# A change to a kernel

A Trainium2 kernel in raw Bass. Each change is traced through the code before it is run; then its result is given, and at the end why.

## The inputs

From the reference program:

~~~python
D_MODEL = 1024
BATCH = 1
SEQ = 256
DEPTH = 2
DEC_BATCH = 8
DEC_SEQ = 1
PAST_LEN = 256
PAGE_SIZE = 128
N_A_LAYERS = DEPTH // 2
N_B_LAYERS = DEPTH - N_A_LAYERS
N_DENSE = (DEPTH + 1) // 2
N_MOE = DEPTH // 2
GLA_HEADS = 4
GLA_KEY_DIM = D_MODEL // 2
GLA_VAL_DIM = D_MODEL
GLA_DK = GLA_KEY_DIM // GLA_HEADS
GLA_DV = GLA_VAL_DIM // GLA_HEADS
GLA_GATE_RANK = 16
GLA_GATE_NORM = 16.0
GLA_CHUNK = 64
GLA_IN_DIM = 2 * GLA_KEY_DIM + 2 * GLA_VAL_DIM + GLA_GATE_RANK
SB_HEADS = 16
SB_HEAD_DIM = D_MODEL // SB_HEADS
SB_QBLOCK = 128
SB_BIAS_INIT = -7.0
D_FF = 2816
N_EXPERTS = 8
TOP_K = 2
D_FF_EXPERT = 3584
EPS = 1e-6
kernel_name = "yoco_gla_stickbreaking_adaln_decoder_step"
~~~

The reference program's inputs, by name, type and shape:

~~~text
x_prompt: float32 [1, 256, 1024]
x_sample: float32 [8, 1, 1024]
cache_k: float32 [20, 128, 16, 64]
cache_v: float32 [20, 128, 16, 64]
state_gla: float32 [1, 8, 4, 128, 256]
page_table: int32 [8, 2]
c_prompt: float32 [1, 1024]
c_sample: float32 [8, 1024]
ada_w: float32 [2, 1024, 6144]
ada_b: float32 [2, 6144]
norm_mix: float32 [2, 1024]
norm_ffn: float32 [2, 1024]
gla_w_in: float32 [1, 1024, 3088]
gla_w_gate2: float32 [1, 16, 512]
gla_b_gate: float32 [1, 512]
gla_norm: float32 [1, 256]
gla_w_out: float32 [1, 1024, 1024]
kv_norm: float32 [1024]
kv_ada_w: float32 [1024, 2048]
kv_ada_b: float32 [2048]
kv_w: float32 [1024, 2048]
sb_w_q: float32 [1, 1024, 1024]
sb_b: float32 [1, 16]
sb_w_out: float32 [1, 1024, 1024]
ffn_w_gate_up: float32 [1, 1024, 5632]
ffn_w_down: float32 [1, 2816, 1024]
moe_w_router: float32 [1, 1024, 8]
moe_b_router: float32 [1, 8]
moe_w_gate_up: float32 [1, 8, 1024, 7168]
moe_w_down: float32 [1, 8, 3584, 1024]
final_norm: float32 [1024]
final_ada_w: float32 [1024, 2048]
final_ada_b: float32 [2048]
~~~

## The kernel

This version passes the check below. Parts that the changes do not touch are left out, as marked.

~~~python
from contextlib import ExitStack
import concourse.bass as bass
from concourse import mybir
ALU = mybir.AluOpType
ACT = mybir.ActivationFunctionType
AX = mybir.AxisListType
F32 = mybir.dt.float32
F32R = mybir.dt.float32r
U32 = mybir.dt.uint32
I32 = mybir.dt.int32
P = 128
D = 1024
KC = D // P
TP = 256
NB = 8
T = TP + NB
# ... lines 17 to 21 left out
GH, DK, DV, C = 4, 128, 256, 64
NCH = TP // C
HALF = C // 2
GR = 16
SH, SD = 16, 64
PAGES = 2
FF, FE, NE = 2816, 3584, 8
# ... lines 29 to 34 stand in the diff
AHEAD = UNITS - 1
CAP = 128
SCATTER_AT, ADD_AT, PUT_AT = 4, 8, 32
TILE = 4096
MIX0, FFN0, KV, MIX1, FFN1, FINAL = range(6)
IN_GLA, IN_GLA_OUT, IN_FFN, IN_KV, IN_Q, IN_SB_OUT = range(6)
# ... lines 41 to 51 left out
STREAM = ([("ada", i) for i in range(4)] + [("gla_in", i) for i in range(6)] + [("ada", i) for i in range(4, 20)]
# ... lines 53 to 57 left out
BASE = len(STREAM)
PER_E = 21
WORK = 13 * 1024 + 96
SPLIT = [t for t in STREAM if t[0] not in ("k_cache", "v_cache")]
UNIT_AT = {t: 4 * n for n, t in enumerate(SPLIT)}
LATE = {UNIT_AT[t] + m for t in (("ada", 20), ("sb_out", 0)) for m in range(AHEAD)}
NU = 4 * len(SPLIT)
BLOCKS = ([("gla_in", i) for i in range(24)] + [("gla_out", i) for i in range(8)] + [("ffn_up", i) for i in range(44)]
# ... lines 66 to 68 left out
BY_ACT = ("gla_in", "kv", "sb_q")
def build(nc, A, O, cap=CAP):
    y_prompt, y_sample, k_prompt, v_prompt, gla_prompt, k_sample, v_sample, gla_sample = O
    ctx = ExitStack()
    with ctx:
# ... lines 74 to 87 left out
        ea = sb("ea", [P, GH, NB])
# ... lines 89 to 91 left out
        sb_bias = sb("sb_bias", [P, SH])
# ... lines 93 to 95 left out
        after = sb("after", [P, P])
        before = sb("before", [P, P])
        not_before = sb("not_before", [P, P])
        upto = sb("upto", [C, C])
        sel_to = sb("sel_to", [SH, NB, NB])
# ... lines 101 to 105 left out
        pb = [psum[:, i * 512:(i + 1) * 512] for i in range(8)]
# ... lines 107 to 115 left out
        def piece(at, shape, work=work):
            n = 1
            for s in shape[1:]:
                n *= s
            v = work[0:shape[0], at:at + n]
            if len(shape) == 3:
                v = v.rearrange("p (a b) -> p a b", a=shape[1])
            if len(shape) == 4:
                v = v.rearrange("p (a b c) -> p a b c", a=shape[1], b=shape[2])
            return v, at + n
        crow, at = piece(0, [NC9, D])
        csilu, at = piece(at, [NC9, D])
        at = 0
        la, at = piece(at, [P, GH, T])
        orstd = la
        t_abs, at = piece(at, [P, GH, T])
# ... lines 132 to 138 stand in the diff
        ko, at = piece(at, [P, 16, HALF])
        qe, at = piece(at, [P, GH, TP])
        dec, at = piece(at, [P, 16])
        w_gate2, _ = piece(at, [GR, GH * DK])
        wr, _ = piece(at + GH * DK, [P, KC, GR])
        vs_tok, _ = piece(at, [NB, D])
        st, at = piece(at, [C, 16, C])
        rT, _ = piece(at, [GR, T])
        vtok = []
        for i in range(2):
            v, at = piece(at, [C, D])
            vtok.append(v)
        ktok, at = piece(at, [C, 2 * GH * DK])
        state = []
        for i in range(2):
            v, at = piece(at, [P, GH, DV])
            state.append(v)
        assert at <= WORK, at
# ... lines 157 to 159 left out
        act_lo = st_sb(stage, "act_lo", [P, FFC, T], F32R)
        silu_a = st_sb(stage, "silu_a", [P, 2, T])
        act32 = st_sb(stage, "act32", [P, 2, T])
        stage.close()
        stage = ExitStack()
        kvq = st_sb(stage, "kvq", [P, 24, T])
# ... lines 166 to 173 stand in the diff
        os_row, at = piece(at, [SH, D], work3)
        qs_tok, at = piece(at, [NB, D], work3)
        os_tok = qs_tok
        assert at <= WORK, at
        stages.close()
        stage = ExitStack()
# ... lines 180 to 214 left out
        S = {}
        def named(*names):
            for n in names:
                S[n] = sem(n)
        named("consts", "c_zero", "small_loaded", "x_loaded", "vec_turned", "vec_kept", "c_silu", "c_turned", "c_hi", "c_kept",
              "x_turned", "x_kept", "hi_ready", "lo_ready", "unit_used", "ada_copied", "ada_turned", "ada_part",
              "ada_kept", "gains_ready", "squared", "ss_done", "ms_ready", "root_ready", "scaled", "h_ready", "hs_ready",
# ... lines 222 to 228 stand in the diff
              "exps_s", "opv_done", "own_ready", "ot_done", "ot_kept", "otT_done", "otT_kept", "logits_done",
              "gates_exp", "gates_exp_done", "gates_ready", "count_done", "most_ready", "htok_turned", "htok_hi",
              "htok_lo", "pick_ready", "put_ready", "put_turned", "put_kept", "gather_done", "xe_hi_ready",
              "xe_lo_ready", "gate_up_kept", "e_silu", "turned", "at_hi_ready", "at_lo_ready", "y_e_kept",
              "scattered", "added", "down_part", "gateT_done", "gateT_kept", "gbc_done", "gbc_kept", "gate_half_done",
              "pair_done", "pair_silu", "pair_kept", "gated_ready", "down_done", "down_kept", "experts_done",
              "y_turned", "y_kept", "y_stored")
        loaded = [sem(f"ring_loaded{i}") for i in range(RING)]
# ... lines 237 to 241 left out
        def read_out(kind, i):
# ... lines 243 to 246 left out
            return S["lo_ready"], UNIT_AT[kind, i] + 4
# ... lines 248 to 276 left out
        def landed(eng, kind, i):
            n = TILE_AT[kind, i]
            eng.wait_ge(loaded[n % RING], lands[n])
        def expert_landed(eng, it, j):
            n = (BASE + j) % RING
            eng.wait_ge(loaded[n], it * (PER_E // RING * 16) + (LAND0[n] + 16 * (j // RING + 1)))
# ... lines 283 to 287 left out
        def _(eng):
# ... lines 289 to 309 left out
            for n, (kind, i) in enumerate(STREAM):
                dst = ring[n % RING]
                if n >= RING:
                    eng.wait_ge(*read_out(*STREAM[n - RING]))
                if kind in ("k_cache", "v_cache"):
                    cache = A["cache_k" if kind == "k_cache" else "cache_v"].rearrange("n s h d -> n s (h d)")
                    for j in range(4):
# ... lines 317 to 319 left out
                        eng.dma_start(dst[:, j * D:(j + 1) * D], cache[at_page]).then_inc(loaded[n % RING], 16)
                    continue
                c = i * 512
                if kind == "ada":
# ... lines 324 to 326 left out
                    eng.dma_start(cols8(dst), rows(w, 0, KC, c, c + 512)).then_inc(loaded[n % RING], 16)
                elif kind == "ffn_up":
                    w = A["ffn_w_gate_up"][0].rearrange("(k p) (s c) -> p k s c", p=P, s=2)[:, :, :, i * 256:(i + 1) * 256]
                    d4 = dst[:].rearrange("p (k s c) -> p k s c", k=KC, s=2)
                    for s in range(2):
                        eng.dma_start(d4[:, :, s, :], w[:, :, s, :]).then_inc(loaded[n % RING], 16)
                elif kind == "ffn_down":
                    k = min(4, FFC - 4 * i)
                    eng.dma_start(dst[:, 0:k * D].rearrange("p (k c) -> p k c", k=k),
                                  rows(A["ffn_w_down"][0], i * 512, k)).then_inc(loaded[n % RING], 16)
                else:
                    w = {"gla_in": A["gla_w_in"][0], "gla_out": A["gla_w_out"][0], "kv": A["kv_w"],
                         "sb_q": A["sb_w_q"][0], "sb_out": A["sb_w_out"][0]}[kind]
                    eng.dma_start(cols8(dst), rows(w, 0, KC, c, c + 512)).then_inc(loaded[n % RING], 16)
            up, down = A["moe_w_gate_up"][0], A["moe_w_down"][0]
            def load(j, it):
                e, i = j // PER_E, j % PER_E
                dst = ring[(BASE + j) % RING]
                expert = it + e
                if i < 14:
                    c = (i % 2) * FE + (i // 2) * 512
                    src, to = up[expert, :, c:c + 512].rearrange("(k p) c -> p k c", p=P), cols8(dst)
                else:
                    lo = (i - 14) * 512
                    src = down[expert, lo:lo + 512, :].rearrange("(k p) c -> p k c", p=P)
                    to = dst[:].rearrange("p (k c) -> p k c", k=4)
                return to, src
            for j in range(RING):
                eng.wait_ge(*read_out(*STREAM[BASE - RING + j]))
                to, src = load(j, 0)
                eng.dma_start(to, src).then_inc(loaded[(BASE + j) % RING], 16)
            with eng.Fori(0, NE - 1) as it:
                for j in range(RING, PER_E + RING):
                    to, src = load(j, it)
                    value = eng.snap(it * (4 * PER_E) + (NU + 4 * (j - RING) + 4))
                    eng.wait_ge(S["lo_ready"], value)
                    eng.dma_start(to, src).then_inc(loaded[(BASE + j) % RING], 16)
            for j in range(RING, PER_E):
                to, src = load(j, NE - 1)
                eng.wait_ge(S["lo_ready"], (NE - 1) * 4 * PER_E + NU + 4 * (j - RING) + 4)
                eng.dma_start(to, src).then_inc(loaded[(BASE + j) % RING], 16)
        @block.gpsimd
        def _(eng):
# ... lines 370 to 382 left out
            eng.affine_select(out=upto[:], in_=ones[0:C, 0:C], compare_op=ALU.is_ge, fill=0.0, base=0,
                              pattern=[[1, C]], channel_multiplier=-1).then_inc(S["consts"], 1)
            eng.affine_select(out=sel_to[:], in_=sel_to[:], compare_op=ALU.not_equal, fill=1.0, base=0,
                              pattern=[[-1, NB], [1, NB]], channel_multiplier=0).then_inc(S["consts"], 1)
            eng.iota(iota[:], pattern=[[1, P]], base=0, channel_multiplier=0,
                     allow_small_or_imprecise_dtypes=True).then_inc(S["consts"], 1)
# ... lines 389 to 403 stand in the diff
            for t, outs in ((0, (k_prompt, v_prompt)), (1, (k_prompt, v_prompt)), (2, (k_sample, v_sample))):
                for s, o in enumerate(outs):
                    flat = o.rearrange("b s h d -> (b s) (h d)")
                    lo = t * P if t < 2 else 0
                    eng.dma_start(flat[lo:lo + TOK[t], :],
                                  kvtok[0:TOK[t], t, s * D:(s + 1) * D]).then_inc(S["kv_stored"], 16)
# ... lines 410 to 421 left out
                        n = TOK[t]
                        last = eng.tensor_scalar(put_tok[0:n, t, :], iota[0:n, :], pos[0:n, t, e:e + 1],
                                                 gate_tok[0:n, t, e:e + 1], ALU.is_equal, ALU.mult)
                    last.then_inc(S["put_ready"], 1)
                eng.memset(pick[:, NE, :, :].bitcast(F32), 0.0).then_inc(S["pick_ready"], 1)
            for t in range(TT):
# ... lines 428 to 435 stand in the diff
        @block.tensor
        def _(eng):
            eng.wait_ge(S["consts"], 11)
            eng.wait_ge(S["small_loaded"], 16 * 16)
            eng.transpose(pb[4][:, 0:P], h[:, 0, 0:P], ident[:])
            eng.transpose(pb[4][:, P:P + VEC_B], h[0:VEC_B, 1, 0:P], ident[0:VEC_B, 0:VEC_B]).then_inc(S["vec_turned"], 1)
# ... lines 442 to 461 left out
            def ada(lo, hi, ends=False):
                for i in range(lo, hi):
                    if i >= 1 and i in ADA_STARTS:
                        eng.wait_ge(S["ada_kept"], i)
                    elif i >= 2:
                        eng.wait_ge(S["ada_kept"], i - 1)
                    for j in range(4):
                        n = UNIT_AT["ada", i] + j
                        has_unit(n)
                        for k in range(2):
                            c = c_split[:, 2 * j + k, 0:CR]
                            to = pb[ADA_BANKS[i]][0:CR, :]
                            eng.matmul(to, c, unit(w_hi, "ada", n)[:, k, :], start=j + k == 0, stop=False)
                            last = eng.matmul(to, c, unit(w_lo, "ada", n)[:, k, :], start=False, stop=j + k == 4)
                        last.then_inc(S["unit_used"], 1)
                    if i not in ADA_STARTS:
                        ada_turn(i - 1)
                if ends:
                    ada_turn(hi - 1)
            eng.wait_ge(S["c_kept"], 1)
            ada(0, 4, ends=True)
# ... lines 483 to 495 left out
            def project(kind, n_tiles, m, first=0):
                for i in range(first, n_tiles):
                    for j in range(4):
                        n, u = BLOCK_AT[kind, 4 * i + j], UNIT_AT[kind, i] + j
# ... lines 500 to 516 left out
            project("gla_in", 1, IN_GLA)
            eng.wait_ge(S["r_kept"], 1)
            for g in range(GH):
                last = eng.matmul(pb[4 + g][:, 0:T], w_gate2[:, g * DK:(g + 1) * DK], rT[:], start=True, stop=True)
            last.then_inc(S["gate_done"], 1)
            project("gla_in", 6, IN_GLA, first=1)
            eng.wait_ge(S["decayed"], 4)
            for c in range(NCH):
                for g in range(GH):
                    u, v = g * NCH + c, c * GH + g
# ... lines 527 to 534 left out
            for c in range(NCH):
# ... lines 536 to 539 left out
                for g in range(GH):
# ... lines 541 to 549 left out
                for g in range(GH):
                    for a in range(2):
                        to = pb[3][:, (2 * g + a) * C:(2 * g + a + 1) * C]
                        last = eng.matmul(to, vtok[c % 2][:, g * DV + a * P:g * DV + (a + 1) * P], st[:, c * GH + g, :],
# ... lines 554 to 558 left out
                for g in range(GH):
                    last = eng.matmul(pb[6 + g // 2][:, (g % 2) * DV:(g % 2 + 1) * DV],
                                      ktok[:, (c % 2) * 512 + g * DK:(c % 2) * 512 + (g + 1) * DK],
                                      vtok[c % 2][:, g * DV:(g + 1) * DV], start=True, stop=True)
                last.then_inc(S["u_done"], 1)
            ada(8, 9, ends=True)
# ... lines 565 to 572 left out
            for b in range(NB + 1):
                if b < NB:
                    if b >= 2:
                        eng.wait_ge(S["s_updated"], b - 1)
                    for a in range(2):
                        last = eng.matmul(pb[4 + 2 * (b % 2) + a], sel(b), vs_tok[:, a * 512:(a + 1) * 512],
                                          start=True, stop=True)
                    last.then_inc(S["vbc_done"], 1)
                if b >= 1:
                    eng.wait_ge(S["s_updated"], b)
# ... lines 583 to 589 stand in the diff
            for g in range(GH):
                eng.wait_ge(S["osq_ready"], g + 1)
                for a in range(2):
                    last = eng.matmul(pb[4 + g][:, 0:T], ones[:], big[:, 2 * g + a, :], start=a == 0, stop=a == 1)
            last.then_inc(S["oss_done"], 1)
            ada(18, 20, ends=True)
# ... lines 596 to 599 left out
            for i in range(6):
# ... lines 601 to 603 left out
                for j in range(8):
                    n, u = BLOCK_AT["ffn_down", 8 * i + j], UNIT_AT["ffn_down", i] + j // 2
# ... lines 606 to 642 left out
            def z_products(g):
                if g >= 1:
                    eng.wait_ge(S["z_ready"], g)
                for a in range(2):
                    to = pb[a]
                    k, q = kvq[a * SD:(a + 1) * SD, g, 0:TP], kvq[a * SD:(a + 1) * SD, 16 + g, 0:TP]
                    eng.matmul(to[:, 0:P], k[:, 0:P], q[:, 0:P], start=True, stop=True)
                    eng.matmul(to[:, P:2 * P], k[:, P:TP], q[:, P:TP], start=True, stop=True)
                    last = eng.matmul(to[:, 2 * P:3 * P], k[:, 0:P], q[:, P:TP], start=True, stop=True)
                last.then_inc(S["z_done"], 1)
            def later_sums(g):
# ... lines 654 to 660 stand in the diff
            def values(g):
# ... lines 662 to 668 stand in the diff
                    eng.matmul(to[:, 0:P], kvtok[:, 0, lo:lo + SD], pg[:, a * P:(a + 1) * P], start=True, stop=True)
                    eng.matmul(to[:, P:TP], kvtok[:, 0, lo:lo + SD], pg[:, 512 + a * P:512 + (a + 1) * P],
                               start=True, stop=False)
                    last = eng.matmul(to[:, P:TP], kvtok[:, 1, lo:lo + SD], pg[:, 256 + a * P:256 + (a + 1) * P],
                                      start=False, stop=True)
                last.then_inc(S["pv_done"], 1)
            eng.wait_ge(S["kv_kept"], 12)
            eng.wait_ge(S["z_s_ready"], NB)
            G = SH // 2
            for g in range(G + 2):
                if g < G:
# ... lines 680 to 689 stand in the diff
            eng.matmul(pb[4][:, 0:128], ones[:], ls[:, 1, :], start=False, stop=True, skip_group_check=True)
            eng.matmul(pb[4][:, 128:256], after[:], ls[:, 1, :], start=True, stop=True).then_inc(S["rcs_done"], 1)
            eng.wait_ge(S["exps_s"], 1)
            eng.wait_ge(S["z_ready"], G)
            eng.wait_ge(S["ada_kept"], 28)
            for b in range(NB + 1):
                if b < NB:
# ... lines 697 to 701 left out
                    for a in range(2):
                        for page in range(PAGES):
                            lo = ((b % 2) * 2 + page) * D + a * 512
                            last = eng.matmul(pb[a][0:SH, :], zs[:, page, b * SH:(b + 1) * SH], vt[:, lo:lo + 512],
# ... lines 706 to 714 left out
            eng.wait_ge(S["pv_kept"], G)
# ... lines 716 to 729 left out
            ada(30, 32, ends=True)
# ... lines 731 to 782 left out
            with eng.Else():
# ... lines 784 to 809 left out
                def scatter(k, done):
                    if k == 0:
                        eng.wait_ge(S["y_e_kept"], done + 1)
                    eng.wait_ge(S["added"], done * 8 + max(k, 1))
# ... lines 814 to 876 left out
        def _(eng):
# ... lines 878 to 882 left out
            def split(m, late=False):
                if m >= NU or m in LATE and not late:
                    return
                kind, i = SPLIT[m // 4]
                ks = chunks_of(kind, i)
                if m % 4 == 0:
                    landed(eng, kind, i)
                if m >= UNITS:
                    eng.wait_ge(S["unit_used"], m - UNITS + 1)
                eng.copy(unit(w_hi, kind, m, ks), quarter(slot(kind, i), kind, m % 4, ks)).then_inc(S["hi_ready"], 1)
            for m in range(AHEAD):
                split(m)
# ... lines 895 to 899 left out
            def ada(lo, hi):
                for i in range(lo, hi):
                    for j in range(4):
                        split(UNIT_AT["ada", i] + j + AHEAD)
                    eng.wait_ge(S["unit_used"], UNIT_AT["ada", i] + 4)
                    if i >= 2:
                        eng.wait_ge(S["ada_turned"], i - 1)
                    eng.copy(ada_row[:, i % 2, :], pb[ADA_BANKS[i]][0:CR, :]).then_inc(S["ada_copied"], 1)
# ... lines 908 to 925 left out
            def block(kind, i):
                u = UNIT_AT[kind, i // 4] + i % 4
                split(u + AHEAD)
                eng.wait_ge(S["unit_used"], u + 1)
                return pb[BLOCK_AT[kind, i] % 4][:, 0:T]
            def split_during(kind, n_tiles, first=0):
                for u in range(4 * first, 4 * n_tiles):
                    split(UNIT_AT[kind, 0] + u + AHEAD)
# ... lines 934 to 938 left out
            def log_sigmoid():
                eng.wait_ge(S["gate_done"], 1)
                for g in range(GH):
# ... lines 942 to 945 left out
                link(eng.activation(t_abs, t_abs, ACT.Exp, scale=-1.0))
                eng.activation(t_abs, t_abs, ACT.Ln, bias=1.0).then_inc(S["log_sig"], 1)
            ends = cum.rearrange("p (u s) t -> p u s t", s=2)[:, :, 1, HALF - 1]
            factors = ((qd, qd), (kd, kd), (qo, qo), (ko, ko),
                       (qe, cum.rearrange("p u t -> p (u t)").rearrange("p (h t) -> p h t", h=GH)),
                       (ke, ke), (dec, ends), (ea[:], la[:, :, TP:T]))
# ... lines 952 to 968 stand in the diff
                    eng.wait_ge(S["u_done"], c - 1)
                eng.copy(vtok[c % 2][:, 0:512], pb[0][0:C, :])
                eng.copy(vtok[c % 2][:, 512:D], pb[1][0:C, :]).then_inc(S["v_kept"], 1)
                eng.copy(ktok[:, (c % 2) * 512:(c % 2 + 1) * 512], pb[2][0:C, :]).then_inc(S["v_kept"], 1)
                ada(4 + c, 5 + c)
            ada(8, 9)
# ... lines 975 to 979 left out
            eng.wait_ge(S["os_kept"], 1)
            for g in range(GH):
                eng.activation(big[:, 2 * g:2 * g + 2, :], h[:, 2 * g:2 * g + 2, :], ACT.Square).then_inc(S["osq_ready"], 1)
            ada(18, 19)
            eng.wait_ge(S["oms_ready"], 1)
            eng.activation(orstd, orstd, ACT.Sqrt).then_inc(S["oroot_ready"], 1)
            ada(19, 20)
            for k in range(KC):
                eng.wait_ge(S["o_ready"], k + 1)
                eng.copy(hh[:, k, :], h[:, k, :]).then_inc(S["hh_ready"], 1)
# ... lines 990 to 997 stand in the diff
                    got = block("ffn_up", 2 * i)
                    if i >= 2:
                        eng.wait_ge(S["kept_dve"], empt[BLOCK_AT["ffn_up", 2 * i - 4]][1])
                    eng.activation(silu_a[:, i % 2, :], got, ACT.Silu).then_inc(S["silu_done"], 1)
                    split(UNIT_AT["ffn_up", 0] + 2 * i + 1 + AHEAD)
                if i >= 1:
                    eng.wait_ge(S["kept_dve"], empt[BLOCK_AT["ffn_up", 2 * i - 2]][1])
                    eng.copy(act_hi[:, i - 1, :], act32[:, (i - 1) % 2, :]).then_inc(S["act_hi_ready"], 1)
            split_during("ffn_down", 6)
# ... lines 1007 to 1013 left out
                eng.copy(kvtok[0:TOK[t], t, q * 512:(q + 1) * 512], pb[4 + i % 2][0:TOK[t], :]).then_inc(S["kv_kept"], 1)
            norm(MIX1)
            for i in range(8):
                eng.copy(kvq[:, 16 + i, :], block("sb_q", i)).then_inc(S["kept_act"], 1)
            eng.wait_ge(S["qs_turned"], 1)
            eng.copy(qs_tok[:, 0:512], pb[4][0:NB, :])
# ... lines 1020 to 1027 stand in the diff
            G = SH // 2
            for m in range(AHEAD):
# ... lines 1030 to 1039 stand in the diff
                if g >= 2:
                    eng.wait_ge(S["pv_done"], g - 1)
                    eng.copy(h[:, g - 2, 0:TP], pb[6 + g % 2][:, 0:TP]).then_inc(S["pv_kept"], 1)
            soft(G, zs, ls)
            eng.wait_ge(S["args_s"], 1)
            eng.activation(zs, zs, ACT.Exp).then_inc(S["exps_s"], 1)
            for m in range(AHEAD):
                split(UNIT_AT["sb_out", 0] + m, late=True)
            eng.wait_ge(S["otT_done"], 1)
            eng.copy(h[:, :, TP:T], pb[5][:, 0:64].rearrange("p (k b) -> p k b", b=NB)).then_inc(S["otT_kept"], 1)
            eng.wait_ge(S["otT_kept"], 1)
            eng.wait_ge(S["pv_kept"], G)
            for k in range(KC):
                eng.copy(hh[:, k, :], h[:, k, :]).then_inc(S["hh_ready"], 1)
            split_during("sb_out", 2)
# ... lines 1055 to 1059 left out
            for t in range(TT):
                last = eng.activation(e2[0:TOK[t], t:t + 1], e2[0:TOK[t], t:t + 1], ACT.Exp)
# ... lines 1062 to 1075 left out
            with eng.Else():
# ... lines 1077 to 1080 left out
                def keep_gathered(done):
                    for a in range(2):
                        eng.wait_ge(S["gather_done"], done + (a + 1))
# ... lines 1084 to 1121 left out
        def _(eng):
# ... lines 1123 to 1127 left out
            def split(m, late=False):
                if m >= NU or m in LATE and not late:
                    return
                kind, i = SPLIT[m // 4]
                ks = chunks_of(kind, i)
                eng.wait_ge(S["hi_ready"], m + 1)
                eng.tensor_tensor(unit(w_lo, kind, m, ks), quarter(slot(kind, i), kind, m % 4, ks),
                                  unit(w_hi, kind, m, ks), ALU.subtract).then_inc(S["lo_ready"], 1)
            eng.memset(c_split[:].bitcast(F32), 0.0).then_inc(S["c_zero"], 1)
            for m in range(AHEAD):
                split(m)
# ... lines 1139 to 1148 left out
            def ada_add(i):
# ... lines 1150 to 1152 left out
                eng.tensor_tensor(to, got[:, :, 0:NC9], vec_a[:, 4 * o:4 * o + 4].unsqueeze(2).to_broadcast([P, 4, NC9]),
                                  ALU.add).then_inc(S["ada_part"], 1)
                eng.wait_ge(S["ada_part"], i + 1)
                eng.tensor_tensor(to, to, got[:, :, LO_ROW:CR], ALU.add).then_inc(S["ada_kept"], 1)
            def ada(lo, hi, ends=False):
                for i in range(lo, hi):
                    for j in range(4):
                        split(UNIT_AT["ada", i] + j + AHEAD)
                    if i not in ADA_STARTS:
                        ada_add(i - 1)
                if ends:
                    ada_add(hi - 1)
            ada(0, 4, ends=True)
            def norm(m):
                eng.wait_ge(S["ada_kept"], ADA_NEEDED[m])
                eng.scalar_tensor_tensor(gain[:, m, :, :], mod[:, SCALE[m]:SCALE[m] + KC, :], 1.0,
                                         vec_b[:, GAIN[m]:GAIN[m] + KC].unsqueeze(2).to_broadcast([P, KC, NC9]),
                                         ALU.add, ALU.mult).then_inc(S["gains_ready"], 1)
                eng.wait_ge(S["gains_ready"], m + 1)
                eng.wait_ge(S["ss_done"], m + 1)
                eng.tensor_scalar(rstd[:], pb[7][:, 0:T], 1.0 / D, EPS, ALU.mult, ALU.add).then_inc(S["ms_ready"], 1)
# ... lines 1174 to 1178 left out
                eng.tensor_tensor(hs, hs, mod[:, SHIFT[m]:SHIFT[m] + KC, 1:NC9], ALU.add).then_inc(S["hs_ready"], 1)
# ... lines 1180 to 1185 left out
            def split_during(kind, n_tiles, first=0):
                for u in range(4 * first, 4 * n_tiles):
                    split(UNIT_AT[kind, 0] + u + AHEAD)
            def add_to_x(got, k, gate, parted, value):
                xs, ts = x[:, k, TP:T], tmp8[:, k, :]
                eng.scalar_tensor_tensor(x[:, k, 0:TP], got[:, 0:TP], mod[:, gate + k, 0:1], x[:, k, 0:TP], ALU.mult, ALU.add)
                eng.tensor_tensor(ts, got[:, TP:T], mod[:, gate + k, 1:NC9], ALU.mult).then_inc(parted, 1)
                eng.wait_ge(parted, value)
                return eng.tensor_tensor(xs, xs, ts, ALU.add)
            parts = [0]
            def add_block(kind, i, gate):
                n = BLOCK_AT[kind, i]
                per = 8 if kind == "ffn_down" else 4
                u = UNIT_AT[kind, i // per] + i % per * 4 // per
                if per == 4 or i % 2 == 0:
                    split(u + AHEAD)
# ... lines 1202 to 1204 left out
                parts[0] += 1
                add_to_x(pb[n % 4], i % 8, gate, S["part_added"], parts[0]).then_inc(S["kept_dve"], 1)
            norm(MIX0)
            low_parts(IN_GLA)
            split_during("gla_in", 2)
            eng.wait_ge(S["log_sig"], 1)
# ... lines 1211 to 1217 stand in the diff
                eng.tensor_copy(dst[:, :, :, 0:d], src[:, :, :, 0:d])
# ... lines 1219 to 1226 stand in the diff
            halves = cum.rearrange("p (u s) t -> p u s t", s=2)
            seam = halves[:, :, 0, HALF - 1:HALF].to_broadcast([P, 16, HALF])
            eng.tensor_tensor(qo, halves[:, :, 1, :], seam, ALU.subtract)
            link(eng.tensor_tensor(ko, seam, halves[:, :, 0, :], ALU.subtract))
            chunks = cum.rearrange("p (u s) t -> p u (s t)", s=2)
# ... lines 1232 to 1239 stand in the diff
            side = lambda v, s: v.rearrange("p h (c s t) -> p h c s t", c=NCH, s=2)[:, :, :, s, :]
            by_chunk = lambda v: v.rearrange("p (h c) t -> p h c t", h=GH)
            for n, (v, w) in enumerate(((by_head(qd), q), (by_head(kd), k), (by_chunk(qo), side(q, 1)),
# ... lines 1243 to 1248 stand in the diff
                got = pb[4 + n].rearrange("p (u t) -> p u t", t=C)
                eng.tensor_tensor(st[:, 8 * n:8 * n + 8, HALF:C], got[0:C, :, HALF:C],
                                  upto[:, HALF:C].unsqueeze(1).to_broadcast([C, 8, HALF]), ALU.mult)
                last = eng.tensor_tensor(st[0:HALF, 8 * n:8 * n + 8, 0:HALF], got[0:HALF, :, 0:HALF],
                                         upto[0:HALF, 0:HALF].unsqueeze(1).to_broadcast([HALF, 8, HALF]), ALU.mult)
            last.then_inc(S["scores_kept"], 1)
            for c in range(NCH):
# ... lines 1256 to 1259 left out
                u = psum[:, 6 * 512:8 * 512].rearrange("p (g v) -> p g v", g=GH)
# ... lines 1261 to 1263 left out
                eng.wait_ge(S["state_ready"], c)
                eng.wait_ge(S["exps_ready"], 7)
                for g in range(GH):
                    last = eng.scalar_tensor_tensor(state[c % 2][:, g, :], state[(c - 1) % 2][:, g, :],
                                                    dec[:, g * NCH + c:g * NCH + c + 1], u[:, g, :], ALU.mult, ALU.add)
                last.then_inc(S["state_ready"], 1)
# ... lines 1270 to 1277 stand in the diff
                eng.wait_ge(S["vbc_done"], b + 1)
                v = psum[:, (4 + 2 * (b % 2)) * 512:(6 + 2 * (b % 2)) * 512].rearrange("p (g v) -> p g v", g=GH)
                for g in range(GH):
                    last = eng.scalar_tensor_tensor(s[:, g, :], v[:, g, :], big[:, GH + g, TP + b:TP + b + 1], s[:, g, :],
                                                    ALU.mult, ALU.add)
                last.then_inc(S["s_updated"], 1)
                ada(9 + b, 10 + b)
            ada(17, 18)
            eng.wait_ge(S["os_done"], NB)
            eng.tensor_copy(h[:, :, TP:T], pb[3][:, 0:64].rearrange("p (k b) -> p k b", b=NB)).then_inc(S["os_kept"], 1)
            eng.wait_ge(S["oss_done"], 1)
            for g in range(GH):
                last = eng.tensor_scalar(orstd[:, g, :], pb[4 + g][:, 0:T], 1.0 / DV, EPS, ALU.mult, ALU.add)
# ... lines 1291 to 1294 left out
            for j in range(KC):
                link(eng.scalar_tensor_tensor(h[:, j, :], h[:, j, :], vec_b[:, GLA_GAIN + j % 2:GLA_GAIN + j % 2 + 1],
                                              orstd[:, j // 2, :], ALU.mult, ALU.mult))
                eng.tensor_tensor(h[:, j, :], h[:, j, :], big[:, 16 + j, :], ALU.mult).then_inc(S["o_ready"], 1)
                if j == 3:
                    ada(19, 20, ends=True)
            low_parts(IN_GLA_OUT)
            for i in range(8):
# ... lines 1303 to 1310 stand in the diff
                    n, u = BLOCK_AT["ffn_up", 2 * i + 1], UNIT_AT["ffn_up", 0] + 2 * i
                    split(u + AHEAD)
                    split(u + 1 + AHEAD)
                    eng.wait_ge(S["unit_used"], u + 2)
                    eng.wait_ge(S["silu_done"], i + 1)
                    if i >= 2:
# ... lines 1317 to 1326 left out
            split_during("kv", 4)
            norm(MIX1)
            low_parts(IN_Q)
            split_during("sb_q", 2)
            for b in range(NB):
# ... lines 1332 to 1335 left out
                for page in range(PAGES):
                    lo = ((b % 2) * 2 + page) * D
                    link(eng.tensor_tensor(prod, slot("k_cache", b // 2)[:, lo:lo + D], qb, ALU.mult))
                    last = eng.tensor_reduce(zs[:, page, b * SH:(b + 1) * SH], prod.rearrange("p (h d) -> p h d", h=SH),
                                             AX.X, ALU.add)
                    if page == 0:
                        link(last)
                last.then_inc(S["z_s_ready"], 1)
                eng.wait_ge(S["z_s_ready"], b + 1)
            for m in range(AHEAD):
                split(UNIT_AT["ada", 20] + m, late=True)
            G = SH // 2
# ... lines 1348 to 1359 stand in the diff
                        got = pb[a]
                        eng.tensor_scalar(of_head(zg[:, 0:512]), got[:, 0:2 * P].rearrange("p (s t) -> p s t", s=2), scale, bias,
                                          ALU.mult, ALU.add)
# ... lines 1363 to 1385 stand in the diff
                                     ALU.mult, ALU.add).then_inc(S["z_ready"], 1)
            eng.wait_ge(S["soft_ready"], G + 1)
            link(eng.scalar_tensor_tensor(ls, zs, 0.0, ls, ALU.max, ALU.add))
            eng.tensor_scalar(ls, ls, -1.0, None, ALU.mult).then_inc(S["l_ready"], 1)
            eng.wait_ge(S["rcs_done"], 1)
            eng.tensor_tensor(zs, zs, pb[4][:, 0:256].rearrange("p (a b) -> p a b", a=PAGES), ALU.add).then_inc(S["args_s"], 1)
            own = ident[0:SH, 0:SH].unsqueeze(2).to_broadcast([SH, SH, SD])
            for b in range(NB):
# ... lines 1394 to 1396 left out
                eng.tensor_tensor(os_row.rearrange("p (h d) -> p h d", h=SH),
                                  psum[0:SH, 0:D].rearrange("p (h d) -> p h d", h=SH), own, ALU.mult).then_inc(S["own_ready"], 1)
            eng.wait_ge(S["ot_done"], NB)
            eng.tensor_copy(os_tok, psum[0:NB, D:2 * D]).then_inc(S["ot_kept"], 1)
            for m in range(AHEAD):
                split(UNIT_AT["sb_out", 0] + m, late=True)
# ... lines 1403 to 1410 left out
            for t in range(TT):
                n = TOK[t]
                lg, tp = logit[0:n, t, :], top[0:n, t, :]
                link(eng.tensor_tensor(lg, pb[4][0:n, t * NE:(t + 1) * NE], router_bias[0:n, :], ALU.add))
                link(eng.max(tp, lg))
                link(eng.max_index(top_i[0:n, t, :], tp, lg))
# ... lines 1417 to 1419 left out
            ada(31, 32, ends=True)
            eng.wait_ge(S["gates_exp_done"], 1)
            for t in range(TT):
                n = TOK[t]
                link(eng.tensor_scalar(w1[0:n, t:t + 1], e2[0:n, t:t + 1], 1.0, None, ALU.add))
# ... lines 1425 to 1431 left out
                eng.tensor_tensor(gate_tok[0:n, t, :], gate_tok[0:n, t, :], hit[0:n, t, :], ALU.add)
                last = eng.tensor_tensor(chosen[0:n, t, :], chosen[0:n, t, :], logit[0:n, t, :], ALU.add)
# ... lines 1434 to 1464 left out
            with eng.Else():
# ... lines 1466 to 1473 left out
                def keep_gathered(done):
                    for a in range(2):
                        eng.wait_ge(S["xe_hi_ready"], done + (a + 1))
                        eng.tensor_tensor(xe_lo[:, 4 * a:4 * a + 4, :], pb[7 - 3 * a].rearrange("p (k c) -> p k c", k=4),
                                          xe_hi[:, 4 * a:4 * a + 4, :], ALU.subtract).then_inc(S["xe_lo_ready"], 1)
                def add_chunk(k, done):
                    eng.wait_ge(S["scattered"], done * 8 + (k + 1))
                    add_to_x(pb[5 + k % 2], k, GATE[FFN1], S["down_part"], done * 8 + (k + 1)).then_inc(S["added"], 1)
# ... lines 1482 to 1511 left out
_OUTS = [(1, TP, D), (NB, 1, D), (1, TP, SH, SD), (1, TP, SH, SD), (1, 1, GH, DK, DV), (NB, 1, SH, SD), (NB, 1, SH, SD),
         (1, NB, GH, DK, DV)]
# ... lines 1514 to 1528 left out
~~~

## The check

Each version is built for the chip and then run in the instruction-level simulator with its race detector on. The run must end, and the outputs must be finite and agree with the reference within bounds. A version can fail by a data race, a semaphore race, a deadlock, NaN or inf, wrong values, a read of memory that it has not written, or a refusal by the build. The simulator fills memory that was never written with NaN and refuses most reads of bytes that still belong to an earlier tile.

## Change 1, to the kernel above

~~~diff
--- before.py
+++ after.py
@@ -29,6 +29,7 @@
 FFC, FEC = FF // P, FE // P
 EPS = 1e-6
 EXP_CAP = 43.0
+S0 = 3
 RING = 3
 UNITS = 4
 QUART = 1024
@@ -132,7 +133,7 @@
         cum_a, _ = piece(GH * T, [P, 32, HALF])
         ke, _ = piece(GH * T, [P, GH, TP])
         cum, at = piece(at, [P, 32, HALF])
-        s0 = [piece(at, [P, GH, DV])[0], piece(at + 1024, [P, GH, DV])[0]]
+        s0 = [piece(at + i * GH * DV, [P, GH, DV])[0] for i in range(S0)]
         qd, at = piece(at, [P, 32, HALF])
         kd, at = piece(at, [P, 32, HALF])
         qo, at = piece(at, [P, 16, HALF])
@@ -166,8 +167,8 @@
         work3 = st_sb(stage, "work3", [P, WORK])
         stage.close()
         kvtok, at = piece(0, [P, TT, 2 * D], work3)
-        z_buf, at = piece(at, [P, 2, 768], work3)
-        l_buf, at = piece(at, [P, 2, 768], work3)
+        z_buf, at = piece(at, [P, 3, 768], work3)
+        l_buf, at = piece(at, [P, 3, 768], work3)
         zs, at = piece(at, [P, PAGES, NB * SH], work3)
         ls, at = piece(at, [P, PAGES, NB * SH], work3)
         prod, _ = piece(at, [P, D], work3)
@@ -222,7 +223,7 @@
               "hh_ready", "hl_ready", "kept_act", "kept_dve", "silu_done", "act_step", "dve_step", "part_added",
               "r_done", "r_kept", "gate_done", "log_sig", "args_ready", "exps_ready", "decayed", "scores_done", "scores_kept",
               "v_turned", "v_kept", "o_done", "o_kept", "u_done", "state_ready", "vs_turned", "vs_kept", "vbc_done",
-              "s_updated", "s0_loaded0", "s0_loaded1", "s0_stored0", "s0_stored1", "os_done", "os_kept", "osq_ready",
+              "s_updated", *(f"s0_{what}{i}" for i in range(S0) for what in ("loaded", "stored")), "os_done", "os_kept", "osq_ready",
               "oss_done", "oms_ready", "oroot_ready", "o_ready", "state_stored", "act_ready", "act_hi_ready", "kv_turned",
               "kv_kept", "kv_stored", "qs_turned", "qs_kept", "qbc_done", "z_s_ready", "z_done", "z_ready", "soft_ready",
               "l_ready", "rc_done", "arg_ready", "p_exp", "p_ready", "pv_done", "pv_kept", "rcs_done", "args_s",
@@ -389,15 +390,16 @@
             src = A["state_gla"][0].rearrange("b h k v -> b k h v")
             dst = gla_sample[0].rearrange("b h k v -> b k h v")
             eng.wait_ge(S["scores_done"], 1)
-            for b in range(NB + 1):
+            for b in range(NB + S0 - 1):
                 if b < NB:
-                    if b >= 2:
-                        eng.wait_ge(S[f"s0_stored{b % 2}"], 16 * (b // 2))
-                        eng.wait_ge(S["os_done"], b - 1)
-                    eng.dma_start(s0[b % 2], src[b]).then_inc(S[f"s0_loaded{b % 2}"], 16)
-                if b >= 1:
-                    eng.wait_ge(S["s_updated"], b)
-                    eng.dma_start(dst[b - 1], s0[(b - 1) % 2]).then_inc(S[f"s0_stored{(b - 1) % 2}"], 16)
+                    if b >= S0:
+                        eng.wait_ge(S[f"s0_stored{b % S0}"], 16 * (b // S0))
+                        eng.wait_ge(S["os_done"], b - S0 + 1)
+                    eng.dma_start(s0[b % S0], src[b]).then_inc(S[f"s0_loaded{b % S0}"], 16)
+                done = b - S0 + 1
+                if done >= 0:
+                    eng.wait_ge(S["s_updated"], done + 1)
+                    eng.dma_start(dst[done], s0[done % S0]).then_inc(S[f"s0_stored{done % S0}"], 16)
             eng.wait_ge(S["state_ready"], NCH)
             eng.dma_start(gla_prompt[0, 0].rearrange("h k v -> k h v"), state[(NCH - 1) % 2]).then_inc(S["state_stored"], 16)
             eng.wait_ge(S["kv_kept"], 12)
@@ -428,8 +430,8 @@
                 eng.wait_ge(S["y_kept"], 2 * t + 2)
                 dst_y = (y_prompt[0, t * P:(t + 1) * P, :] if t < 2 else y_sample.rearrange("b s d -> (b s) d"))
                 eng.dma_start(dst_y, ytok[0:TOK[t], t, :]).then_inc(S["y_stored"], 16)
-            eng.wait_ge(S["s0_stored0"], 16 * NB // 2)
-            eng.wait_ge(S["s0_stored1"], 16 * NB // 2)
+            for i in range(S0):
+                eng.wait_ge(S[f"s0_stored{i}"], 16 * len(range(i, NB, S0)))
             eng.wait_ge(S["state_stored"], 16)
             eng.wait_ge(S["kv_stored"], 16 * 6)
             eng.wait_ge(S["y_stored"], 16 * TT)
@@ -583,7 +585,7 @@
                     for g in range(GH):
                         for a in range(2):
                             at8 = (2 * g + a) * NB + b - 1
-                            last = eng.matmul(pb[3][:, at8:at8 + 1], s0[(b - 1) % 2][:, g, a * P:(a + 1) * P],
+                            last = eng.matmul(pb[3][:, at8:at8 + 1], s0[(b - 1) % S0][:, g, a * P:(a + 1) * P],
                                               big[:, g, TP + b - 1:TP + b], start=True, stop=True)
                     last.then_inc(S["os_done"], 1)
                 ada(9 + b, 10 + b)
@@ -654,7 +656,7 @@
                 eng.wait_ge(S["l_ready"], g + 1)
                 if g >= 1:
                     eng.wait_ge(S["arg_ready"], g)
-                lg = l_buf[:, g % 2, :]
+                lg = l_buf[:, g % 3, :]
                 eng.matmul(pb[4], after[:], lg[:, 0:512], start=True, stop=True)
                 eng.matmul(pb[5][:, 0:256], after[:], lg[:, 512:768], start=True, stop=False)
                 eng.matmul(pb[5][:, 0:256], ones[:], lg[:, 256:512], start=False, stop=True).then_inc(S["rc_done"], 1)
@@ -662,7 +664,7 @@
                 eng.wait_ge(S["p_ready"], g + 1)
                 if g >= 2:
                     eng.wait_ge(S["pv_kept"], g - 1)
-                pg = z_buf[:, g % 2, :]
+                pg = z_buf[:, g % 3, :]
                 for a in range(2):
                     lo = D + (2 * g + a) * SD
                     to = pb[6 + g % 2][a * SD:(a + 1) * SD, :]
@@ -680,10 +682,10 @@
                     z_products(g)
                 if 1 <= g <= G:
                     later_sums(g - 1)
+                if g < G:
+                    ada(20 + g, 21 + g, ends=g == G - 1)
                 if g >= 2:
                     values(g - 2)
-                if g < G:
-                    ada(20 + g, 21 + g, ends=g == G - 1)
             eng.wait_ge(S["l_ready"], G + 1)
             eng.wait_ge(S["arg_ready"], G)
             eng.matmul(pb[4][:, 0:128], after[:], ls[:, 0, :], start=True, stop=False, skip_group_check=True)
@@ -952,17 +954,15 @@
             for i in range(24):
                 if i == 5:
                     log_sigmoid()
-                if i >= 18:
+                if i >= 15 and i - 15 < 8:
                     eng.wait_ge(S["args_ready"], 1)
-                    eng.activation(*factors[i - 18], ACT.Exp).then_inc(S["exps_ready"], 1)
+                    eng.activation(*factors[i - 15], ACT.Exp).then_inc(S["exps_ready"], 1)
                 got = block("gla_in", i)
                 if i < 4:
                     ins = eng.activation(big[:, i, :], got, ACT.Copy, scale=float(DK) ** -0.5)
                 else:
                     ins = eng.activation(big[:, i, :], got, ACT.Copy if i < 16 else ACT.Silu)
                 ins.then_inc(S["kept_act"], 1)
-            for to, arg in factors[6:]:
-                eng.activation(to, arg, ACT.Exp).then_inc(S["exps_ready"], 1)
             for c in range(NCH):
                 eng.wait_ge(S["v_turned"], c + 1)
                 if c >= 2:
@@ -990,8 +990,8 @@
             split_during("gla_out", 2)
             eng.wait_ge(S["kept_dve"], empt[BLOCK_AT["gla_out", 7]][1])
             norm(FFN0)
-            eng.wait_ge(S["s0_stored0"], 16 * NB // 2)
-            eng.wait_ge(S["s0_stored1"], 16 * NB // 2)
+            for i in range(S0):
+                eng.wait_ge(S[f"s0_stored{i}"], 16 * len(range(i, NB, S0)))
             eng.wait_ge(S["state_stored"], 16)
             for i in range(FFC + 1):
                 if i < FFC:
@@ -1020,8 +1020,8 @@
             eng.copy(qs_tok[:, 512:D], pb[5][0:NB, :]).then_inc(S["qs_kept"], 1)
             def soft(g, z, to):
                 eng.wait_ge(S["z_ready"], g + 1)
-                if 2 <= g < SH // 2:
-                    eng.wait_ge(S["rc_done"], g - 1)
+                if 3 <= g < SH // 2:
+                    eng.wait_ge(S["rc_done"], g - 2)
                 link(eng.activation(to, z, ACT.Abs))
                 link(eng.activation(to, to, ACT.Exp, scale=-1.0))
                 eng.activation(to, to, ACT.Ln, bias=1.0).then_inc(S["soft_ready"], 1)
@@ -1030,10 +1030,10 @@
                 split(UNIT_AT["ada", 20] + m, late=True)
             for g in range(G + 2):
                 if g < G:
-                    soft(g, z_buf[:, g % 2, :], l_buf[:, g % 2, :])
+                    soft(g, z_buf[:, g % 3, :], l_buf[:, g % 3, :])
                 if 1 <= g <= G:
                     eng.wait_ge(S["arg_ready"], g)
-                    zg = z_buf[:, (g - 1) % 2, :]
+                    zg = z_buf[:, (g - 1) % 3, :]
                     eng.activation(zg, zg, ACT.Exp).then_inc(S["p_exp"], 1)
                 if g < G:
                     ada(20 + g, 21 + g)
@@ -1211,7 +1211,9 @@
             link(eng.scalar_tensor_tensor(la, la, 0.0, t_abs, ALU.min, ALU.subtract))
             link(eng.tensor_scalar(la, la, 1.0 / 16.0, None, ALU.mult))
             four = lambda v: v.rearrange("p (h c s) t -> p h c (s t)", h=GH, c=NCH)
-            split_during("gla_in", 3, first=2)
+            u_in = UNIT_AT["gla_in", 2] + AHEAD
+            split(u_in)
+            split(u_in + 1)
             src = la[:, :, 0:TP].rearrange("p h (c t) -> p h c t", t=C)
             for n, d in enumerate((1, 2, 4, 8, 16, 32)):
                 dst = four(cum_a if n % 2 == 0 else cum)
@@ -1219,8 +1221,7 @@
                 link(eng.tensor_tensor(dst[:, :, :, d:C], src[:, :, :, d:C], src[:, :, :, 0:C - d], ALU.add))
                 src = dst
                 if n % 2 == 1:
-                    for u in range(2):
-                        split(UNIT_AT["gla_in", 3] + n - 1 + u + AHEAD)
+                    split(u_in + 2 + n // 2)
             mid = cum[:, :, HALF // 2 - 1:HALF // 2].to_broadcast([P, 32, HALF])
             link(eng.tensor_tensor(qd, cum, mid, ALU.subtract))
             eng.tensor_scalar(kd, qd, -1.0, EXP_CAP, ALU.mult, ALU.min)
@@ -1232,8 +1233,8 @@
             eng.tensor_tensor(ke.rearrange("p h t -> p (h t)").rearrange("p (u t) -> p u t", u=16),
                               chunks[:, :, C - 1:C].to_broadcast([P, 16, C]), chunks, ALU.subtract)
             eng.tensor_scalar(qd, qd, EXP_CAP, None, ALU.min).then_inc(S["args_ready"], 1)
-            for u in range(6, 12):
-                split(UNIT_AT["gla_in", 3] + u + AHEAD)
+            for u in range(5, 9):
+                split(u_in + u)
             eng.wait_ge(S["kept_act"], 8)
             q, k = big[:, 0:GH, 0:TP], big[:, GH:2 * GH, 0:TP]
             by_head = lambda v: v.rearrange("p (h u) t -> p h (u t)", h=GH)
@@ -1243,6 +1244,8 @@
                                         (by_chunk(ko), side(k, 0)), (qe, q), (ke, k))):
                 eng.wait_ge(S["exps_ready"], n + 1)
                 eng.tensor_tensor(v, v, w, ALU.mult).then_inc(S["decayed"], 1)
+                split(u_in + 9 + n)
+            split(u_in + 15)
             link(eng.memset(st[HALF:C, :, 0:HALF], 0.0))
             eng.wait_ge(S["scores_done"], 1)
             for n in range(2):
@@ -1270,8 +1273,8 @@
             ada(8, 9, ends=True)
             eng.wait_ge(S["exps_ready"], 8)
             for b in range(NB):
-                eng.wait_ge(S[f"s0_loaded{b % 2}"], 16 * (b // 2 + 1))
-                s = s0[b % 2]
+                eng.wait_ge(S[f"s0_loaded{b % S0}"], 16 * (b // S0 + 1))
+                s = s0[b % S0]
                 for g in range(GH):
                     last = eng.tensor_scalar(s[:, g, :], s[:, g, :], ea[:, g, b:b + 1], None, ALU.mult)
                 link(last)
@@ -1303,8 +1306,8 @@
                 add_block("gla_out", i, GATE[MIX0])
             norm(FFN0)
             low_parts(IN_FFN)
-            eng.wait_ge(S["s0_stored0"], 16 * NB // 2)
-            eng.wait_ge(S["s0_stored1"], 16 * NB // 2)
+            for i in range(S0):
+                eng.wait_ge(S[f"s0_stored{i}"], 16 * len(range(i, NB, S0)))
             eng.wait_ge(S["state_stored"], 16)
             for i in range(FFC + 1):
                 if i < FFC:
@@ -1348,12 +1351,12 @@
             scale = float(SD) ** -0.5
             mask4 = lambda v: v[:].unsqueeze(1).to_broadcast([P, 4, P])
             as4 = lambda v: v.rearrange("p (a t) -> p a t", t=P)
-            for g in range(G + 1):
+            for g in range(G + 2):
                 if g < G:
                     eng.wait_ge(S["z_done"], g + 1)
-                    if g >= 2:
-                        eng.wait_ge(S["pv_done"], g - 1)
-                    zg = z_buf[:, g % 2, :]
+                    if g >= 3:
+                        eng.wait_ge(S["pv_done"], g - 2)
+                    zg = z_buf[:, g % 3, :]
                     for a in range(2):
                         bias = sb_bias[:, 2 * g + a:2 * g + a + 1]
                         of_head = lambda v: v.rearrange("p (s a t) -> p s a t", s=2, a=2)[:, :, a, :]
@@ -1363,23 +1366,25 @@
                         last = eng.tensor_scalar(zg[:, 512 + a * P:512 + (a + 1) * P],
                                                  got[:, 2 * P:3 * P], scale, bias, ALU.mult, ALU.add)
                     last.then_inc(S["z_ready"], 1)
-                if g >= 1:
-                    zg = z_buf[:, (g - 1) % 2, :]
-                    eng.wait_ge(S["rc_done"], g)
-                    eng.tensor_tensor(zg[:, 0:512], zg[:, 0:512], pb[4], ALU.add)
-                    eng.tensor_tensor(zg[:, 512:768], zg[:, 512:768], pb[5][:, 0:256], ALU.add).then_inc(S["arg_ready"], 1)
-                if g < G:
-                    zg, lg = z_buf[:, g % 2, :], l_buf[:, g % 2, :]
-                    eng.wait_ge(S["soft_ready"], g + 1)
+                if 1 <= g <= G:
+                    zg, lg = z_buf[:, (g - 1) % 3, :], l_buf[:, (g - 1) % 3, :]
+                    eng.wait_ge(S["soft_ready"], g)
+                    eng.wait_ge(S["z_ready"], g)
                     link(eng.scalar_tensor_tensor(lg, zg, 0.0, lg, ALU.max, ALU.add))
                     eng.tensor_tensor(as4(lg[:, 0:512]), as4(lg[:, 0:512]), mask4(not_before), ALU.mult)
                     eng.tensor_scalar(lg[:, 512:768], lg[:, 512:768], -1.0, None, ALU.mult).then_inc(S["l_ready"], 1)
                     link(eng.tensor_tensor(as4(zg[:, 0:512]), as4(zg[:, 0:512]), mask4(before), ALU.mult))
+                if g < G:
                     ada(20 + g, 21 + g, ends=g == G - 1)
-                if g >= 1:
-                    zg = z_buf[:, (g - 1) % 2, :]
-                    eng.wait_ge(S["p_exp"], g)
+                if g >= 2:
+                    zg = z_buf[:, (g - 2) % 3, :]
+                    eng.wait_ge(S["p_exp"], g - 1)
                     eng.tensor_tensor(as4(zg[:, 0:512]), as4(zg[:, 0:512]), mask4(before), ALU.mult).then_inc(S["p_ready"], 1)
+                if 1 <= g <= G:
+                    zg = z_buf[:, (g - 1) % 3, :]
+                    eng.wait_ge(S["rc_done"], g)
+                    eng.tensor_tensor(zg[:, 0:512], zg[:, 0:512], pb[4], ALU.add)
+                    eng.tensor_tensor(zg[:, 512:768], zg[:, 512:768], pb[5][:, 0:256], ALU.add).then_inc(S["arg_ready"], 1)
             rows16 = lambda v: v.rearrange("p a b -> p (a b)").rearrange("p (a b) -> p a b", b=SH)
             eng.scalar_tensor_tensor(rows16(zs), rows16(zs), scale,
                                      sb_bias[:].unsqueeze(1).to_broadcast([P, PAGES * NB, SH]),
~~~

### Trace

1. Hunks in order:
- `S0 = 3`; `s0` gets three 1024-word pieces.
- `z_buf` and `l_buf` grow from 2 to 3 slots of 768 words, in `work3`.
- `s0_loaded/stored` semaphores become three each.
- The gpsimd s0 loop gets a new trip count and depth; the end waits are counted per slot.
- PE `os` matmul uses `% S0`; `later_sums`/`values` use `% 3`; PE `ada(20+g)` moves ahead of `values`.
- ACT gate exps move to i = 15..22, and the tail loop goes.
- ACT and DVE s0_stored waits follow the slots.
- ACT `soft` waits for `rc_done` g-2; its buffers are taken `% 3`.
- DVE gla_in splits are spread differently; the s0 loop uses `% S0`.
- DVE attention loop is reordered over G+2 trips.

2. s0 space. `la` is 0..1056, `t_abs` ends at 2112, `cum` at 3136. The slots are 3136..4160 (qd), 4160..5184 (kd) and 5184..6208 (qo 512 + ko 512). Does slot 2 hit `qe`? It starts at 6208, so no. The loads follow `wait_ge(S["scores_done"], 1)`, the same value DVE takes before reading every score, so qo and ko are finished with.

3. s0 loop, b = 0..9. b=0,1 load. b=2 loads slot 2, waits s_updated 1, stores 0. b=3 waits stored0>=16 (issued at b=2) and os_done>=1, then reloads slot 0. b=7 waits stored1>=32 (store 4, issued at b=6) and os_done>=5. b=9 stores 7. The totals are 3, 3, 2 stores, matching `len(range(i, NB, S0))`. DVE waits 16*(b//3+1), e.g. b=5 takes loaded2>=32. This ring closes.

4. work3 space. kvtok 6144, z_buf to 8448, l_buf to 10752, zs to 11008, ls to 11264. os_row ends at 12288 and qs_tok at 13312; WORK is 13408, so the assert holds. qs_tok now lies over old `state` words (12288..13312). ACT, its writer, waits `state_stored` before FFN, which closes that.

5. gla_in splits, with base = UNIT_AT["gla_in", 0] and AHEAD = 3. DVE has done base+3..10, then u_in = base+11: 11, 12, then 13, 14, 15 at n = 1, 3, 5, then args_ready. ACT before i=15 has run `block` up to 14, so the hi units reach base+17 and unit base+14 needs lo base+14, already issued. Is there a cycle at i=15? No. Then DVE does 16..19; 19 needs ACT block 16, whose own unit needs lo 16. Trip n does base+20+n: n=0 needs block 17 (lo 17 done), n=5 does 25 via block 22 (lo 21 done at block 21). The last is 26 via block 23 (lo 22 done). The sequence is gapless and ends at 26, where the old one did.

6. The exps cover i-15 = 0..7, all eight factors in the old order, so `exps_ready` n+1 still names the same buffer; values 7 and 8 are still reached for `dec` and `ea`.

7. Attention buffers. DVE writes slot g%3 after pv_done>=g-2, i.e. values(g-3) finished. ACT `soft(g)` for g=3 waits rc_done 1, the reader of l slot 0. The slots themselves are sound.

8. Attention order, DVE. Trip g is: z to `z_ready`; for 1<=g<=G the l work to `l_ready`; `ada(20 + g, 21 + g, ...)`; for g>=2 the mask to `p_ready`; then `rc_done` g and the adds to `arg_ready`. Before the change the `arg_ready` adds of trip g stood ahead of `ada(20+g)`. Can ada now block them?

9. ACT trip g keeps its order: `soft(g)`, then `eng.wait_ge(S["arg_ready"], g)` and Exp, then `ada(20 + g, 21 + g)`. DVE's ada calls `split(UNIT_AT["ada", i] + j + AHEAD)`, which waits `S["hi_ready"], m + 1`; ACT's matching split in its own ada makes that increment.

10. Trip 0. Let U = UNIT_AT["ada", 20]. The late splits bring hi_ready to U+3. ACT runs soft(0), then ada(20): units U+3..U+6, so hi_ready reaches U+7. DVE writes z slot 0 and runs ada(20): units U+3..U+6 need hi_ready up to U+7, which is met once ACT gets there. PE's ada(20) can follow.

11. Trip 1. DVE writes z slot 1 (z_done 2 comes from PE after z_ready 1), takes soft_ready 1, and posts l_ready 1. It enters ada(21), whose j=0 unit is UNIT_AT["ada", 21]+3 = U+7 and waits hi_ready>=U+8. ACT runs soft(1), which needs z_ready 2 (posted), then waits arg_ready>=1. hi_ready stands at U+7. The ACT split of unit U+7 is in ada(21), behind that wait. The only `arg_ready` increment in trip 1 is DVE's adds, behind its ada(21).

12. Does anything break this circle? U+7 is not in LATE, which holds U..U+2 and the sb_out starts, so `split` does not return early. ACT is the unit splitter that increments hi_ready, once per unit. No earlier arg_ready exists, since trip 0 skips the block. The STREAM lines for ada 20 onward are left out, but U+7 is the last unit of tile 21 itself, handled only in ada(21). PE can post rc_done 1 after l_ready 1, yet DVE is not there to take it. The Trainium skill (PSUM page) calls the ScalarE and VectorE queues strict FIFO, so neither adds nor split can overtake. The circle is ACT waits arg_ready 1, DVE waits hi_ready U+8.

13. PE `ada` ahead of `values` adds nothing worse: PE only waits for lo units that DVE would supply.

14. Weighing: the s0 ring, exps, split schedule and space all close. The DVE/ACT circle at g=1 does not depend on timing and comes before any later attention result. The forecast is a run that stops there with engines waiting on each other.

Verdict before the run: it deadlocks (chance of passing: 3 in 100).

### Result

The version deadlocked.

~~~text
DeadlockException: Deadlock detected!
simulate(): machine quiescent with 54 timeline(s) still parked — deadlock:
  core 0 I-1076: parked on SemWait { wait: SyncWait { sync_type: semaphore, id: 201, ant_name: Some("most_ready"), wait_mode: sem_ge_imm, wait_value: Some(1), wait_reg: None }, receive_overhead_ns: 8 }
  core 0 I-11792: parked on SemWait { wait: SyncWait { sync_type: semaphore, id: 112, ant_name: Some("hi_ready"), wait_mode: sem_ge_imm, wait_value: Some(212), wait_reg: None }, receive_overhead_ns: 7 }
  core 0 I-480: parked on SemWait { wait: SyncWait { sync_type: semaphore, id: 113, ant_name: Some("lo_ready"), wait_mode: sem_ge_imm, wait_value: Some(212), wait_reg: None }, receive_overhead_ns: 0 }
[cut]
~~~

## Trying a fix

Steps 11 and 12 found it: the parked wait for `hi_ready` 212 is DVE's U+8, with U = 204 if tile 20 is the 52nd split tile, likely. The cut message shows no `arg_ready` wait. ACT's `ada` must precede that wait; DVE's new order then stays.

~~~diff
--- before.py
+++ after.py
@@ -1032,10 +1032,9 @@
                 if g < G:
                     soft(g, z_buf[:, g % 3, :], l_buf[:, g % 3, :])
+                    ada(20 + g, 21 + g)
                 if 1 <= g <= G:
                     eng.wait_ge(S["arg_ready"], g)
                     zg = z_buf[:, (g - 1) % 3, :]
                     eng.activation(zg, zg, ACT.Exp).then_inc(S["p_exp"], 1)
-                if g < G:
-                    ada(20 + g, 21 + g)
                 if g >= 2:
                     eng.wait_ge(S["pv_done"], g - 1)
~~~

In trip g ACT now splits after `soft(g)`, which needs only `z_ready` g+1 and `rc_done` g-2. PE reaches `ada(20 + g)` once `l_ready` g is posted, ahead of DVE's `ada`. DVE then finds `rc_done` g and posts `arg_ready` g. `p_exp` g-1 comes from ACT's trip g-1, so `values` closes too. No count or buffer changes. The left-out bank choices and turns of `ada` are the remaining risk, and look smaller than the gain. Chance of passing: 86 in 100.

The patched version passed the check.

The run confirms that the moved ACT call breaks the cycle and that nothing hidden behind it fails in this check; the patched version was not run on a chip. The patch cures the fault and keeps every part of the change. It gives up ACT's Exp ahead of `ada(20 + g, 21 + g)`: that Exp now follows the tile's splits and row copy.

## Why change 1 failed

The rule comes from the code's own waits: an engine that stops at a wait makes none of the increments that stand behind it, so two engines must not each hold back what the other waits for. The hang page of the Trainium skill lists unsatisfiable semaphore waits as a cause.

Before the change DVE's adds, which increment `arg_ready`, stood ahead of its `ada(20 + g, ...)`. That order protected ACT's wait. A chip would hang too (not run).

The trace in hindsight. The forecast before the run of change 1 was right, and step 11 decided it.

Step 13 is false: "PE only waits for lo units that DVE would supply". PE's `ada` also has `eng.wait_ge(S["ada_kept"], i)` or, in the other branch, `eng.wait_ge(S["ada_kept"], i - 1)`. For these waits its conclusion holds, since DVE supplies `ada_kept` as well.

Step 12 noted the left-out STREAM lines; its argument is relative to U and needs from them only that `ada` tile 21 directly follows tile 20 in `SPLIT`. The other recounts hold: splits up to base+26, work3 up to 13312 of 13408, s0 stores 3, 3, 2. The patched version keeps the s0 ring, the exp move and the three-slot buffers, so its pass settles those doubts for this check.

To carry over. When a semaphore producer on one engine is moved behind a shared lockstep routine such as `ada`, check whether the other engine waits for that producer before its own call of the routine; run the first trip in which both waits exist with real counts.
